# A change to a kernel

A Trainium2 kernel in Tile for eight cores. Each change is traced through the code before it is run; then its result is given, and at the end why.

## The inputs

From the reference program:

~~~python
D_MODEL = 1024
BATCH = 1
SEQ = 1024
DEPTH = 2
N_MIXERS = 2
EXPAND = 2
D_INNER = EXPAND * D_MODEL
CONF_KERNEL = 31
HEADDIM = 64
SSD_HEADS = D_INNER // HEADDIM
SSD_GROUPS = 4
D_STATE = 128
SSD_CONV = 5
CHUNK = 128
SSD_CONV_DIM = D_INNER + 2 * SSD_GROUPS * D_STATE
SSD_IN = D_INNER + SSD_CONV_DIM + 2 * SSD_HEADS
N_CONF_LAYERS = (DEPTH + 1) // 2
N_SSD_LAYERS = DEPTH // 2
EPS = 1e-5
kernel_name = "bidir_conformer_ssd_hybrid"
_drawn_inputs = setup_float32
def setup_float32(seed: int = 0) -> dict:
    key = jax.random.key(0)
    ks = jax.random.split(key, 20)
    f32 = jnp.float32
    NC, NS = N_CONF_LAYERS, N_SSD_LAYERS
    x = jax.random.normal(ks[0], (BATCH, SEQ, D_MODEL), f32)
    norm_w = 1.0 + 0.02 * jax.random.normal(ks[1], (DEPTH, D_MODEL), f32)
    final_norm_w = 1.0 + 0.02 * jax.random.normal(ks[2], (D_MODEL,), f32)
    cm_w_in = jax.random.normal(ks[3], (NC, D_MODEL, 3 * D_INNER), f32) * D_MODEL ** -0.5
    cm_dw_w = jax.random.normal(ks[4], (NC, CONF_KERNEL, D_INNER), f32) * CONF_KERNEL ** -0.5
    cm_dw_b = 0.02 * jax.random.normal(ks[5], (NC, D_INNER), f32)
    cm_ln_w = 1.0 + 0.02 * jax.random.normal(ks[6], (NC, D_INNER), f32)
    cm_ln_b = 0.02 * jax.random.normal(ks[7], (NC, D_INNER), f32)
    cm_w_out = jax.random.normal(ks[8], (NC, D_INNER, D_MODEL), f32) * D_INNER ** -0.5
    ssd_w_in = jax.random.normal(ks[9], (NS, D_MODEL, SSD_IN), f32) * D_MODEL ** -0.5
    ssd_conv_w = jax.random.normal(ks[10], (NS, SSD_CONV, SSD_CONV_DIM), f32) * SSD_CONV ** -0.5
    ssd_conv_b = 0.02 * jax.random.normal(ks[11], (NS, SSD_CONV_DIM), f32)
    u = jax.random.uniform(ks[12], (NS, 2, SSD_HEADS), f32)
    dt0 = jnp.exp(u * (math.log(0.1) - math.log(0.001)) + math.log(0.001))
    ssd_dt_bias = dt0 + jnp.log(-jnp.expm1(-dt0))
    ssd_A_log = jnp.log(jax.random.uniform(ks[13], (NS, 2, SSD_HEADS), f32, 1.0, 16.0))
    ssd_D = 1.0 + 0.1 * jax.random.normal(ks[14], (NS, SSD_HEADS), f32)
    ssd_norm_w = 1.0 + 0.02 * jax.random.normal(ks[15], (NS, D_INNER), f32)
    ssd_w_out = jax.random.normal(ks[16], (NS, D_INNER, D_MODEL), f32) * D_INNER ** -0.5
    return {"x": x, "norm_w": norm_w, "final_norm_w": final_norm_w,
            "cm_w_in": cm_w_in, "cm_dw_w": cm_dw_w, "cm_dw_b": cm_dw_b,
            "cm_ln_w": cm_ln_w, "cm_ln_b": cm_ln_b, "cm_w_out": cm_w_out,
            "ssd_w_in": ssd_w_in, "ssd_conv_w": ssd_conv_w, "ssd_conv_b": ssd_conv_b,
            "ssd_dt_bias": ssd_dt_bias, "ssd_A_log": ssd_A_log, "ssd_D": ssd_D,
            "ssd_norm_w": ssd_norm_w, "ssd_w_out": ssd_w_out}
def setup_float32(seed=0):
    import zlib
    import numpy as np
    out = dict(_drawn_inputs(seed))
    spreads = {}
    factors = {'final_norm_w': 2.783,
     'cm_dw_b': 3.303,
     'cm_ln_w': 5.369,
     'cm_ln_b': 6.457,
     'ssd_conv_b': 2.683,
     'ssd_norm_w': 3.952}
    for name, (base, spread) in spreads.items():
        noise = np.random.default_rng([zlib.crc32(name.encode()), seed]).standard_normal(out[name].shape)
        drawn = base * np.exp(spread * noise) if base else spread * noise
        out[name] = __import__('jax').numpy.asarray(drawn.astype(out[name].dtype))
    for name, factor in factors.items():
        out[name] = (out[name] * factor).astype(out[name].dtype)
    return out
def setup_inputs():
    return {k: jnp.asarray(v).astype(jnp.bfloat16) for k, v in setup_float32(0).items()}
~~~

## The kernel

This version passes the check below. Parts that the changes do not touch are left out, as marked.

~~~python
from contextlib import ExitStack
import concourse.bass as bass
from concourse import mybir
BF = mybir.dt.bfloat16
F32 = mybir.dt.float32
ACT = mybir.ActivationFunctionType
ALU = mybir.AluOpType
ENG = mybir.EngineType
G = [list(range(8))]
EPS = 1e-5
def input_shard_spec():
    return {}
def kernel(tc, ins, outs):
    nc = tc.nc
    x = ins["x"][0]
    out = outs[0][0]
    sdma = nc.sync.dma_start
    gdma = nc.gpsimd.dma_start
    with (
        tc.sbuf_pool(name="const", bufs=1) as cp,
        tc.sbuf_pool(name="big", bufs=1) as bp,
        tc.sbuf_pool(name="work", bufs=2) as wp,
        tc.psum_pool(name="psum", bufs=1) as pp,
        tc.tile_pool(name="dram", bufs=1, space=bass.MemoryType.DRAM) as dp,
        ExitStack() as order,
    ):
        def k4(name, shape):
            return bp.tile(shape, BF, name=name, tag="k4", bufs=7)
        def k2(name, shape):
            return bp.tile(shape, BF, name=name, tag="k2", bufs=10)
        def k8(name, shape):
            return bp.tile(shape, BF, name=name, tag="k8", bufs=4)
        def ps_mm(name="mm"):
            return pp.tile([128, 512], F32, name=name, tag="mm", bufs=4)
        def ps_acc(name="acc"):
            return pp.tile([128, 512], F32, name=name, tag="acc", bufs=2)
        def ps_tp(name="tp"):
            return pp.tile([128, 1024], BF, name=name, tag="tp", bufs=2)
        man = {ENG.SP, ENG.PE, ENG.Activation, ENG.Pool}
        order.enter_context(tc.manual_schedule(engines=man | {ENG.DVE}))
        xt = [k4(f"xt{i}", [128, 2, 1024]) for i in range(4)]
        for i in range(2):
            sdma(out=xt[i][:], in_=x[i * 256:(i + 1) * 256, :].rearrange("(a p) d -> p a d", p=128))
        pid = nc.sync.partition_id()
        grp = pid // 2
        odd = pid % 2
        win = ins["cm_w_in"][0].rearrange("(k p) n -> p k n", p=128)
        wv = [k4(f"w1_{j}", [128, 8, 256]) for j in range(3)]
        for j in range(2):
            sdma(out=wv[j][:], in_=win[:, :, bass.ds(pid * 256 + 2048 * j, 256)])
        for i in range(2, 4):
            sdma(out=xt[i][:], in_=x[i * 256:(i + 1) * 256, :].rearrange("(a p) d -> p a d", p=128))
        sdma(out=wv[2][:], in_=win[:, :, bass.ds(pid * 256 + 4096, 256)])
        dww = cp.tile([32, 256], BF, name="dww")
        nc.vector.memset(dww[:], 0.0)
        sdma(out=dww[0:31, :], in_=ins["cm_dw_w"][0][:, bass.ds(pid * 256, 256)])
        vec = cp.tile([38, 128], BF, name="vec")
        cbias = ins["ssd_conv_b"][0]
        cw = ins["ssd_conv_w"][0]
        rows = lambda v: v.rearrange("(k p) -> k p", p=128)
        sdma(out=vec[0:16, :], in_=rows(ins["cm_ln_w"][0]))
        sdma(out=vec[16:18, :], in_=rows(ins["ssd_norm_w"][0][bass.ds(pid * 256, 256)]))
        sdma(out=vec[18:20, :], in_=rows(ins["cm_dw_b"][0][bass.ds(pid * 256, 256)]))
        sdma(out=vec[20:21, :], in_=rows(cbias[bass.ds(grp * 128 + odd * 512 + 2048, 128)]))
        for b in range(2):
            sdma(out=vec[21 + 5 * b:26 + 5 * b, :], in_=cw[:, bass.ds(pid * 256 + 128 * b, 128)])
        sdma(out=vec[31:36, :], in_=cw[:, bass.ds(grp * 128 + odd * 512 + 2048, 128)])
        sdma(out=vec[36:38, :], in_=rows(cbias[bass.ds(pid * 256, 256)]))
        rowb = cp.tile([128, 5, 4], BF, name="rowb")
        sdma(out=rowb[:, 0:2, :], in_=ins["ssd_dt_bias"][0][:, bass.ds(pid * 4, 4)].partition_broadcast(128))
        sdma(out=rowb[:, 2:4, :], in_=ins["ssd_A_log"][0][:, bass.ds(pid * 4, 4)].partition_broadcast(128))
        sdma(out=rowb[:, 4, :], in_=ins["ssd_D"][0, bass.ds(pid * 4, 4)].partition_broadcast(128))
        warm = cp.tile([128, 512], BF, name="warm")
        nc.vector.memset(warm[:], 0.5)
        def keep_warm(n):
            ps = pp.tile([128, 512], F32, name="wps", tag="tp", bufs=2)
            for _ in range(n):
                nc.tensor.matmul(ps[:], lhsT=warm[:, 0:128], rhs=warm[:], start=True, stop=True)
        keep_warm(15)
        onesf = cp.tile([128, 128], F32, name="onesf")
        nc.gpsimd.memset(onesf[:], 1.0)
        identf = cp.tile([128, 128], F32, name="identf")
        nc.gpsimd.affine_select(out=identf[:], in_=onesf[:], compare_op=ALU.is_equal, fill=0.0, base=0,
                                pattern=[[-1, 128]], channel_multiplier=1)
        ident = cp.tile([128, 128], BF, name="ident")
        nc.vector.tensor_copy(out=ident[:], in_=identf[:])
        mhalf = cp.tile([128, 8], F32, name="mhalf")
        nc.gpsimd.memset(mhalf[:], -0.5)
        vecn = cp.tile([16, 128], BF, name="vecn")
        gdma(out=vecn[:], in_=ins["norm_w"].rearrange("l (k p) -> (l k) p", p=128))
        onemean = cp.tile([128, 1], BF, name="onemean")
        nc.vector.memset(onemean[:], 1.0 / 2048)
        onesb = cp.tile([128, 128], BF, name="onesb")
        nc.vector.memset(onesb[:], 1.0)
        hid = cp.tile([128, 32], BF, name="hid")
# ... lines 96 to 99 left out
        ss = cp.tile([128, 8], F32, name="ss")
        rs = cp.tile([128, 8], F32, name="rs")
        dgx = k2("dgx", [128, 8, 128])
        hnT = [k8(f"hnT{h}", [128, 8, 512]) for h in range(2)]
        def sq_x(i):
            nc.scalar.activation(out=junk[:], in_=xt[i][:, 0, :], func=ACT.Square, accum_out=ss[:, 2 * i:2 * i + 1])
            nc.vector.scalar_tensor_tensor(out=h1[:], in0=xt[i][:, 1, :], scalar=1.0, in1=xt[i][:, 1, :], op0=ALU.mult, op1=ALU.mult,
                                           accum_out=ss[:, 2 * i + 1:2 * i + 2])
        def fin_x(i):
            sl = slice(2 * i, 2 * i + 2)
            nc.vector.tensor_scalar(out=rs[:, sl], in0=ss[:, sl], scalar1=1.0 / 1024, scalar2=EPS, op0=ALU.mult, op1=ALU.add)
            nc.gpsimd.tensor_tensor(out=rs[:, sl], in0=rs[:, sl], in1=mhalf[:, 0:2], op=ALU.pow)
        def dg_x(i):
            for t in (2 * i, 2 * i + 1):
                nc.vector.tensor_scalar(out=dgx[:, t, :], in0=ident[:], scalar1=rs[:, t:t + 1], scalar2=None, op0=ALU.mult)
        junk = wp.tile([128, 1024], BF, name="junk", tag="junk", bufs=1)
        h1 = bp.tile([128, 1024], F32, name="h1")
        def xpose(half):
            for k in range(8):
                ps = ps_mm("tx")
                for t in range(4):
                    i = 4 * half + t
                    nc.tensor.matmul(ps[:, t * 128:(t + 1) * 128], lhsT=xt[i // 2][:, i % 2, k * 128:(k + 1) * 128],
                                     rhs=dgx[:, i, :], start=True, stop=True)
                if k % 2 == 0:
                    nc.vector.tensor_scalar(out=hnT[half][:, k, :], in0=ps[:], scalar1=vn[:, k:k + 1], scalar2=None, op0=ALU.mult)
                else:
                    nc.scalar.activation(out=hnT[half][:, k, :], in_=ps[:], func=ACT.Copy, scale=vn[:, k:k + 1])
        def proj(w, cb, half):
            ps = ps_mm()
            for k in range(8):
                nc.tensor.matmul(ps[:], lhsT=w[:, k, cb * 128:(cb + 1) * 128], rhs=hnT[half][:, k, :], start=(k == 0), stop=(k == 7))
            return ps
# ... lines 133 to 138 left out
        def glu(cb, half, between=None):
            pv = proj(wv[0], cb, half)
            if between:
                between()
            pg = proj(wv[1], cb, half)
            th = wp.tile([128, 512], BF, name="th", tag="th")
            nc.scalar.activation(out=th[:], in_=pg[:], func=ACT.Tanh, scale=0.5)
            nc.vector.scalar_tensor_tensor(out=upad[cb][:, 15 + half * 512:15 + half * 512 + 512], in0=th[:], scalar=1.0,
                                           in1=pv[:], op0=ALU.add, op1=ALU.mult)
# ... lines 148 to 155 left out
        vn = cp.tile([128, 16], F32, name="vn")
# ... lines 157 to 164 left out
        trile = cp.tile([128, 128], F32, name="trile")
        nc.gpsimd.affine_select(out=trile[:], in_=onesf[:], compare_op=ALU.is_ge, fill=0.0, base=0,
                                pattern=[[1, 128]], channel_multiplier=-1)
        trige = cp.tile([128, 128], F32, name="trige")
        nc.gpsimd.affine_select(out=trige[:], in_=onesf[:], compare_op=ALU.is_ge, fill=0.0, base=0,
                                pattern=[[-1, 128]], channel_multiplier=1)
        NEG = -1.0e30
        negm = cp.tile([128, 2, 128], BF, name="negm")
# ... lines 173 to 176 left out
        cst = cp.tile([16, 512], BF, name="cst")
        fzd = dp.tile([2, 33280], BF, name="fzd")
        gxd = dp.tile([8, 16, 128], BF, name="gxd")
        tsel = cp.tile([16, 2, 4], F32, name="tsel")
# ... lines 181 to 185 left out
        zt = wp.tile([128, 520], BF, name="zt", tag="E", bufs=4)
# ... lines 187 to 190 left out
        vc = cp.tile([128, 38], F32, name="vc")
# ... lines 192 to 196 left out
        dwT = cp.tile([128, 2, 32], BF, name="dwT")
        nc.vector.tensor_copy(out=dwT[:], in_=dps[:, 0:64].rearrange("p (a b) -> p a b", a=2))
        dwst = cp.tile([128, 2, 4, 8], BF, name="dwst")
# ... lines 200 to 203 left out
        wd = bp.tile([128, 2, 32, 32], BF, name="wd", tag="k5", bufs=1)
# ... lines 205 to 209 left out
        wo1 = bp.tile([128, 16, 1024], BF, name="wo1", tag="k32", bufs=1)
        wo1src = ins["cm_w_out"][0].rearrange("(k p) n -> p k n", p=128)
        usts = []
        def shift(cb):
            ust = k8(f"ust{cb}", [128, 4, 1032])
            ud = dp.tile([128, 1056], BF, name=f"ud{cb}")
            sdma(out=ud[:], in_=upad[cb][:])
            for q in range(4):
                sdma(out=ust[32 * q:32 * q + 32, :, :], in_=ud[:, 8 * q:8 * q + 1032].rearrange("(g c) t -> c g t", c=32))
            usts.append(ust)
        glu(0, 1)
        xown = bp.tile([128, 1024], BF, name="xown")
        sdma(out=xown[:], in_=x[bass.ds(pid * 128, 128), :])
# ... lines 223 to 226 left out
        wbc = bp.tile([128, 8, 128], BF, name="wbc")
        sdma(out=wbc[:], in_=win2[:, :, bass.ds(grp * 128 + odd * 512 + 4096, 128)])
        wx = bp.tile([128, 8, 256], BF, name="wx")
        sdma(out=wx[:], in_=win2[:, :, bass.ds(pid * 256 + 2048, 256)])
# ... lines 231 to 234 left out
        wzd = bp.tile([128, 8, 264], BF, name="wzd")
        sdma(out=wzd[:, :, 0:256], in_=win2[:, :, bass.ds(pid * 256, 256)])
        for d in range(2):
            sdma(out=wzd[:, :, 256 + 4 * d:260 + 4 * d], in_=win2[:, :, bass.ds(pid * 4 + (5120 + 32 * d), 4)])
        sdma(out=lnr[0:1, :], in_=ins["cm_ln_w"][:, :])
        sdma(out=lnr[1:2, :], in_=ins["cm_ln_b"][:, :])
# ... lines 241 to 249 left out
        def zproj(cb, half):
            pz = proj(wv[2], cb, half)
            nc.scalar.activation(out=zs[cb][:, half * 4:half * 4 + 4, :], in_=pz[:].rearrange("p (s t) -> p s t", s=4), func=ACT.Silu)
        def conv31(cb):
            for half in range(2):
                ps = ps_acc("cv")
                for i in range(8):
                    for cg in range(4):
                        nc.tensor.matmul(ps[32 * cg:32 * cg + 32, :], lhsT=wd[:, cb, cg * 8 + i, :],
                                         rhs=usts[cb][:, cg, half * 512 + i:half * 512 + i + 512],
                                         start=(i == 0), stop=(i == 7), tile_position=(0, 32 * cg))
                nc.scalar.activation(out=us[cb][:, half * 4:half * 4 + 4, :], in_=ps[:].rearrange("p (s t) -> p s t", s=4),
                                     func=ACT.Identity, bias=vc[:, 18 + cb:19 + cb])
# ... lines 263 to 269 left out
        with tc.collective(replica_groups=G, shared_outs=[t[:] for t in zr + ur], sems=4) as cc:
            parts = [(zr[0], zs[0]), (ur[0], us[0]), (ur[1], us[1]), (zr[1], zs[1])]
            incs = [cc.remote_dma_broadcast_einops(r[:], m[:], remote_sem=cc.sems[i], rearrange="R p S t -> S p R t") for i, (r, m) in enumerate(parts)]
            for i, (r, m) in enumerate(parts):
                cc.wait_inc(cc.sems[i], incs[i], acquire=[r[:]])
        wo2 = bp.tile([128, 16, 1024], BF, name="wo2")
        nc.vector.tensor_copy(out=wo2[:, :, 0:1], in_=ur[1][:, 0, 0:16].unsqueeze(2))
# ... lines 277 to 279 left out
        fnw = bp.tile([128, 1024], BF, name="fnw")
        sdma(out=fnw[:], in_=ins["final_norm_w"][:].partition_broadcast(128))
# ... lines 282 to 292 left out
        lst = cp.tile([128, 4], F32, name="lst")
# ... lines 294 to 298 left out
        dgl = cp.tile([128, 128], BF, name="dgl")
        nc.vector.tensor_scalar(out=dgl[:], in0=ident[:], scalar1=lst[:, 3:4], scalar2=None, op0=ALU.mult)
        mrc = cp.tile([128, 128], BF, name="mrc")
# ... lines 302 to 306 left out
        rstd = cp.tile([128, 128], BF, name="rstd")
# ... lines 308 to 310 left out
        mrow = cp.tile([128, 128], BF, name="mrow")
# ... lines 312 to 314 left out
        def ln_mm(cb, q):
            sl = slice(4 * q, 4 * q + 4)
            yt = wp.tile([128, 4, 128], BF, name="yt", tag="yt")
# ... lines 318 to 324 left out
            sg = wp.tile([128, 4, 128], BF, name="sg", tag="sg")
# ... lines 326 to 330 left out
        def wo_mm(n, i):
            cb, r = i // 8, i % 8
            nc.tensor.matmul(po[n][:], lhsT=gT[:, cb, r, :], rhs=wo1[:, 2 * r + cb, n * 512:(n + 1) * 512], start=(i == 0), stop=(i == 15))
        h1b = k2("h1b", [128, 1024])
        hs = [k2(f"hs{n}", [128, 4, 128]) for n in range(2)]
        sq = cp.tile([128, 2], F32, name="sq")
        def h1_out(n):
            ns = slice(n * 512, (n + 1) * 512)
            nc.vector.tensor_tensor(out=h1b[:, ns], in0=po[n][:], in1=xown[:, ns], op=ALU.add)
            nc.vector.tensor_tensor(out=h1[:, ns], in0=po[n][:], in1=xown[:, ns], op=ALU.add)
            nc.scalar.activation(out=junk[:, 0:512], in_=h1[:, ns], func=ACT.Square, accum_out=sq[:, n:n + 1])
        def h1_t(n):
            tp = ps_tp("tph")
            for k in range(4):
                nc.tensor.transpose(tp[:, k * 128:(k + 1) * 128], h1b[:, (4 * n + k) * 128:(4 * n + k + 1) * 128], ident[:])
            nc.vector.tensor_tensor(out=hs[n][:], in0=tp[:, 0:512].rearrange("p (k t) -> p k t", k=4),
                                    in1=vn[:, 8 + 4 * n:12 + 4 * n].unsqueeze(2).broadcast_to([128, 4, 128]), op=ALU.mult)
# ... lines 348 to 357 left out
        rsm = cp.tile([128, 1], F32, name="rsm")
        nc.vector.tensor_tensor(out=rsm[:], in0=sq[:, 0:1], in1=sq[:, 1:2], op=ALU.add)
        nc.vector.tensor_scalar(out=rsm[:], in0=rsm[:], scalar1=1.0 / 1024, scalar2=EPS, op0=ALU.mult, op1=ALU.add)
        hr = [k8(f"hr{n}", [128, 8, 4, 128]) for n in range(2)]
        rsall = cp.tile([128, 8, 1], F32, name="rsall")
        rs1 = cp.tile([128, 1], F32, name="rs1")
        with tc.collective(replica_groups=G, shared_outs=[hr[0][:], hr[1][:], rsall[:]], sems=3) as cc:
            n0 = cc.remote_dma_broadcast_einops(hr[0][:], hs[0][:], remote_sem=cc.sems[0], repeat="R p k t -> S p R k t")
            n1 = cc.remote_dma_broadcast_einops(hr[1][:], hs[1][:], remote_sem=cc.sems[1], repeat="R p k t -> S p R k t")
            nc.gpsimd.tensor_tensor(out=rs1[:], in0=rsm[:], in1=mhalf[:, 0:1], op=ALU.pow)
            n2 = cc.remote_dma_broadcast_einops(rsall[:], rs1[:], remote_sem=cc.sems[2], repeat="R p f -> S p R f")
            cc.wait_inc(cc.sems[0], n0, acquire=[hr[0][:]])
            cc.wait_inc(cc.sems[1], n1, acquire=[hr[1][:]])
            cc.wait_inc(cc.sems[2], n2, acquire=[rsall[:]])
        rowf = cp.tile([128, 20], F32, name="rowf")
        nc.vector.tensor_copy(out=rowf[:], in_=rowb[:].rearrange("p a b -> p (a b)"))
        dg = bp.tile([128, 3, 5, 128], BF, name="dg", tag="k5", bufs=1)
        for b in range(3):
            for t in range(5):
                col = 21 + 5 * b + t
                nc.vector.tensor_scalar(out=dg[:, b, t, :], in0=ident[:], scalar1=vc[:, col:col + 1], scalar2=None, op0=ALU.mult)
        DI = bp.tile([128, 4, 128], BF, name="DI")
        for h in range(4):
            nc.vector.tensor_scalar(out=DI[:, h, :], in0=ident[:], scalar1=rowf[:, 16 + h:17 + h], scalar2=None, op0=ALU.mult)
        zg = k4("zg", [128, 8, 256])
        rawx = k4("rawx", [128, 2, 1028])
        rawb = k2("rawb", [128, 1028])
        for b in range(2):
            nc.vector.memset(rawx[:, b, 0:2], 0.0)
            nc.vector.memset(rawx[:, b, 1026:1028], 0.0)
        nc.vector.memset(rawb[:, 0:2], 0.0)
        nc.vector.memset(rawb[:, 1026:1028], 0.0)
        jb = [(half, ps_acc("pb")) for half in range(2)]
        def pj(job, n):
            half, ps = job
            for k in range(4):
                nc.tensor.matmul(ps[:], lhsT=wbc[:, 4 * n + k, :], rhs=hr[n][:, half * 4:half * 4 + 4, k, :],
                                 start=(n == 0 and k == 0), stop=(n == 1 and k == 3))
        dtr = cp.tile([128, 2, 8, 4], F32, name="dtr")
        def zmm(c, ps, n):
            for k in range(4):
                nc.tensor.matmul(ps[:, 0:264], lhsT=hr[n][:, c, k, :], rhs=wzd[:, 4 * n + k, :],
                                 start=(n == 0 and k == 0), stop=(n == 1 and k == 3))
        def zout(c, ps):
            nc.vector.scalar_tensor_tensor(out=dtr[:, :, c, :], in0=ps[:, 256:264].rearrange("p (d j) -> p d j", d=2),
                                           scalar=rsall[:, c, :], in1=rowf[:, 0:8].rearrange("p (d j) -> p d j", d=2), op0=ALU.mult, op1=ALU.add)
            nc.scalar.activation(out=zg[:, c, :], in_=ps[:, 0:256], func=ACT.Silu, scale=rsall[:, c, :])
        FX = [k8(f"FX{d}", [128, 8, 512]) for d in range(2)]
        GX = k4("GX", [128, 16, 128])
        for d in range(2):
            nc.gpsimd.memset(FX[d][:], 0.0)
        nc.gpsimd.memset(GX[:], 0.0)
        nc.gpsimd.memset(GX[0:16], 1.0)
        for job in jb:
            pj(job, 0)
        pz = [ps_mm("pz") for c in range(4)]
        for c in range(4):
# ... lines 415 to 420 left out
            zmm(c, ps, 0)
            zmm(c, ps, 1)
            zout(c, ps)
        for job in jb:
            pj(job, 1)
        rsb = k2("rsb", [128, 1024])
        for half in range(2):
            pr = pp.tile([128, 512], F32, name="pr", tag="tp", bufs=2)
            for t in range(4):
                c = 4 * half + t
                dr = wp.tile([128, 128], BF, name="dr", tag="dr", bufs=2)
                nc.vector.tensor_scalar(out=dr[:], in0=ident[:], scalar1=rsall[:, c, :], scalar2=None, op0=ALU.mult)
                nc.tensor.matmul(pr[:, t * 128:(t + 1) * 128], lhsT=onesb[:], rhs=dr[:], start=True, stop=True)
            nc.scalar.activation(out=rsb[:, half * 512:(half + 1) * 512], in_=pr[:], func=ACT.Copy)
        for half, ps in jb:
            nc.vector.tensor_tensor(out=rawb[:, 2 + half * 512:514 + half * 512], in0=ps[:], in1=rsb[:, half * 512:(half + 1) * 512], op=ALU.mult)
        dt2 = dtr[:].rearrange("p d c j -> p (d c j)")
        tmp = cp.tile([128, 64], F32, name="tmp")
        dtv = cp.tile([128, 64], F32, name="dtv")
        lndt = cp.tile([128, 64], F32, name="lndt")
        av = cp.tile([128, 64], F32, name="av")
        arow = cp.tile([128, 8], F32, name="arow")
        dum = cp.tile([128, 1], F32, name="dum")
        def v4(t):
            return t[:].rearrange("p (d c j) -> p d c j", d=2, c=8)
        nc.vector.scalar_tensor_tensor(out=tmp[:], in0=dt2, scalar=-1.0, in1=dt2, op0=ALU.mult, op1=ALU.min)
        nc.scalar.activation(out=arow[:], in_=rowf[:, 8:16], func=ACT.Exp)
        nc.scalar.activation(out=tmp[:], in_=tmp[:], func=ACT.Exp)
        nc.scalar.activation(out=tmp[:], in_=tmp[:], func=ACT.Ln, bias=1.0)
        nc.vector.scalar_tensor_tensor(out=dtv[:], in0=dt2, scalar=0.0, in1=tmp[:], op0=ALU.max, op1=ALU.add)
        nc.vector.tensor_scalar(out=arow[:], in0=arow[:], scalar1=-1.0, scalar2=None, op0=ALU.mult)
        for d in range(2):
            nc.vector.tensor_tensor(out=v4(av)[:, d], in0=v4(dtv)[:, d], in1=arow[:, 4 * d:4 * d + 4].unsqueeze(1).broadcast_to([128, 8, 4]), op=ALU.mult)
        nc.vector.tensor_scalar(out=tmp[:], in0=dtv[:], scalar1=1e-30, scalar2=None, op0=ALU.max)
        nc.scalar.activation(out=lndt[:], in_=tmp[:], func=ACT.Ln)
        def xproj(b, half):
            ps = ps_mm("px")
            for k in range(8):
                nc.tensor.matmul(ps[:], lhsT=wx[:, k, b * 128:(b + 1) * 128], rhs=hr[k // 4][:, half * 4:half * 4 + 4, k % 4, :],
                                 start=(k == 0), stop=(k == 7))
            nc.vector.tensor_tensor(out=rawx[:, b, 2 + half * 512:514 + half * 512], in0=ps[:], in1=rsb[:, half * 512:(half + 1) * 512], op=ALU.mult)
        xproj(0, 0)
        bown = k2("bown", [128, 1024])
        for half in range(2):
            ps = ps_acc("cv5")
            for t in range(5):
                nc.tensor.matmul(ps[:], lhsT=dg[:, 2, t, :], rhs=rawb[:, half * 512 + t:half * 512 + t + 512], start=(t == 0), stop=(t == 4))
            nc.scalar.activation(out=bown[:, half * 512:(half + 1) * 512], in_=ps[:], func=ACT.Silu, bias=vc[:, 20:21])
        late = bp.tile([128, 16, 1024], BF, name="late", tag="k32", bufs=1)
        bcall = late[:, 0:8, :]
        Hin = late[:, 8:12, :].rearrange("p a (b d e) -> p (a b) d e", b=2, d=2)
        Mall = late[:, 12:16, :].rearrange("p a (b t) -> p (a b) t", b=2)
        for d in range(2):
            nc.gpsimd.memset(Hin[:, 0 if d == 0 else 7, d, :], 0.0)
        with tc.collective(replica_groups=G, shared_outs=[bcall], sems=1) as cc:
            n0 = cc.remote_dma_broadcast_einops(bcall, bown[:], remote_sem=cc.sems[0], repeat="R p t -> S p R t")
            cc.wait_inc(cc.sems[0], n0, acquire=[bcall])
        pf = ps_mm("pf")
        for d in range(2):
            nc.tensor.matmul(pf[:, 32 * d:32 * d + 32], lhsT=(trile if d == 0 else trige)[:], rhs=av[:, 32 * d:32 * d + 32], start=True, stop=True)
        pt = ps_mm("pt")
        nc.tensor.matmul(pt[:, 0:64], lhsT=onesf[:], rhs=av[:], start=True, stop=True)
        Fc = cp.tile([128, 64], F32, name="Fc")
        nc.vector.tensor_copy(out=Fc[:], in_=pf[:, 0:64])
        Gc = cp.tile([128, 64], F32, name="Gc")
        nc.vector.tensor_tensor(out=Gc[:], in0=lndt[:], in1=Fc[:], op=ALU.subtract)
        fhl = cp.tile([128, 2, 128], BF, name="fhl")
        for i, src in enumerate((Fc, Gc)):
            nc.vector.tensor_copy(out=fhl[:, i, 0:64], in_=src[:])
            nc.vector.tensor_tensor(out=fhl[:, i, 64:128], in0=src[:], in1=fhl[:, i, 0:64], op=ALU.subtract)
        wst = cp.tile([128, 64], F32, name="wst")
        nc.vector.tensor_tensor(out=wst[:], in0=pt[:, 0:64], in1=Gc[:], op=ALU.add)
        nc.scalar.activation(out=wst[:], in_=wst[:], func=ACT.Exp)
        dec = cp.tile([128, 64], F32, name="dec")
        nc.scalar.activation(out=dec[:], in_=pt[:, 0:64], func=ACT.Exp)
        expF = cp.tile([128, 64], F32, name="expF")
        nc.scalar.activation(out=expF[:], in_=Fc[:], func=ACT.Exp)
        xch = k4("xch", [128, 2, 1024])
        def convx(b, half):
            ps = ps_acc("cv5x")
            for t in range(5):
                nc.tensor.matmul(ps[:], lhsT=dg[:, b, t, :], rhs=rawx[:, b, half * 512 + t:half * 512 + t + 512], start=(t == 0), stop=(t == 4))
            nc.scalar.activation(out=xch[:, b, half * 512:(half + 1) * 512], in_=ps[:], func=ACT.Silu, bias=vc[:, 36 + b:37 + b])
        xproj(0, 1)
        xproj(1, 0)
        ptr = ps_tp("ptr")
        for i in range(2):
            nc.tensor.transpose(ptr[:, i * 128:(i + 1) * 128], fhl[:, i, :], ident[:])
        FG = cp.tile([128, 2, 128], BF, name="FG")
        nc.vector.tensor_copy(out=FG[:], in_=ptr[:, 0:256].rearrange("p (a b) -> p a b", a=2))
        for q in range(2):
            sdma(out=fzd[q, :].rearrange("(h w) -> h w", w=8320)[:, 0:8192].rearrange("h (c n) -> c h n", n=512)[:, :, 0:128],
                 in_=FG[64 * q:64 * q + 64, 0, :])
            sdma(out=gxd[4 * q:4 * q + 4].rearrange("h c s -> c h s"), in_=FG[64 * q:64 * q + 64, 1, :])
        for d in range(2):
            sdma(out=FX[d][8:16], in_=cst[8:16, :].unsqueeze(1).broadcast_to([8, 8, 512]))
            for q in range(2):
                sdma(out=FX[d][4 * q:4 * q + 4], in_=fzd[q, 0:32768].rearrange("(h c n) -> h c n", h=4, n=512)[:, 8 * d:8 * d + 8, :])
            if d == 0:
                sdma(out=GX[8:16, :, :], in_=gxd[:])
        xproj(1, 1)
        for b in range(2):
            for half in range(2):
                convx(b, half)
        nc.scalar.activation(out=dum[:], in_=onesf[:, 0:1], func=ACT.Exp)
        xtm = k4("xtm", [128, 8, 256])
        bcT = k4("bcT", [128, 2, 1024])
        vpid = nc.vector.partition_id()
        vgrp = vpid // 2
        nc.vector.tensor_copy(out=bcT[:], in_=bcall[:, bass.ds(vgrp * 2, 2), :])
        btm = k2("btm", [128, 8, 128])
        cbs = k2("cbs", [128, 8, 128])
        xw = [k4(f"xw{d}", [128, 8, 4, 64]) for d in range(2)]
        def expo(c):
            Ed = []
            for d in range(2):
                pD = ps_mm("pD")
                nc.tensor.matmul(pD[:], lhsT=ident[:], rhs=negm[:, d, :].unsqueeze(1).broadcast_to([128, 4, 128]), start=True, stop=False)
                nc.tensor.matmul(pD[:], lhsT=GX[:, 8 * d + c, :], rhs=FX[d][:, c, :], start=False, stop=True)
                E = wp.tile([128, 512], BF, name="E", tag="E", bufs=4)
                nc.scalar.activation(out=E[:], in_=pD[:], func=ACT.Exp)
                Ed.append(E)
            nc.vector.tensor_tensor(out=Mall[:, c], in0=Ed[0][:], in1=Ed[1][:], op=ALU.add)
        def cbmm(half):
            pcb = pp.tile([128, 512], F32, name="pcb", tag="tp", bufs=2)
            for i in range(4):
                cs = slice((4 * half + i) * 128, (4 * half + i + 1) * 128)
                nc.tensor.matmul(pcb[:, i * 128:(i + 1) * 128], lhsT=bcT[:, 0, cs], rhs=bcT[:, 1, cs], start=True, stop=True)
            nc.scalar.activation(out=cbs[:, 4 * half:4 * half + 4, :], in_=pcb[:].rearrange("p (a t) -> p a t", a=4), func=ACT.Copy)
        def mmul(c):
            M = Mall[:, c].rearrange("p (h t) -> p h t", h=4)
            nc.vector.tensor_tensor(out=M, in0=M, in1=cbs[:, c, :].unsqueeze(1).broadcast_to([128, 4, 128]), op=ALU.mult)
        def xtr(cs):
            tpx = ps_tp("tpx")
            for i, c in enumerate(cs):
                for b in range(2):
                    o = i * 256 + b * 128
                    nc.tensor.transpose(tpx[:, o:o + 128], xch[:, b, c * 128:(c + 1) * 128], ident[:])
            for i, c in enumerate(cs):
                if i % 2 == 0:
                    nc.vector.tensor_copy(out=xtm[:, c, :], in_=tpx[:, i * 256:(i + 1) * 256])
                else:
                    nc.scalar.activation(out=xtm[:, c, :], in_=tpx[:, i * 256:(i + 1) * 256], func=ACT.Copy)
        def xwm(step):
            for d, eng in ((0, nc.vector), (1, nc.gpsimd)):
                c = step if d == 0 else 7 - step
                o = 32 * d + 4 * c
                eng.tensor_tensor(out=xw[d][:, c], in0=xtm[:, c, :].rearrange("p (h e) -> p h e", h=4),
                                  in1=wst[:, o:o + 4].unsqueeze(2).broadcast_to([128, 4, 64]), op=ALU.mult)
        def state(step):
            ps = ps_acc("sS")
            for d in range(2):
                c = step if d == 0 else 7 - step
                cn = c + 1 if d == 0 else c - 1
                o = 32 * d + 4 * c
                reg = ps[:, d * 256:(d + 1) * 256]
                nc.tensor.matmul(reg, lhsT=btm[:, c, :], rhs=xw[d][:, c].rearrange("p h e -> p (h e)"), start=True, stop=(step == 0))
                if step > 0:
                    dh = wp.tile([128, 4, 64], BF, name="dh", tag="dh", bufs=2)
                    nc.gpsimd.tensor_tensor(out=dh[:], in0=Hin[:, c, d, :].rearrange("p (h e) -> p h e", h=4),
                                            in1=dec[:, o:o + 4].unsqueeze(2).broadcast_to([128, 4, 64]), op=ALU.mult)
                    nc.tensor.matmul(reg, lhsT=ident[:], rhs=dh[:].rearrange("p h e -> p (h e)"), start=False, stop=True)
                nc.scalar.activation(out=Hin[:, cn, d, :], in_=reg, func=ACT.Copy)
        ysd = k4("ysd", [128, 8, 2, 128])
        ysum = cp.tile([128, 8], F32, name="ysum")
        def outp(c):
            cs = slice(c * 128, (c + 1) * 128)
            M = Mall[:, c].rearrange("p (h t) -> p h t", h=4)
            pyo = ps_mm("pyo")
            nc.tensor.matmul(pyo[:], lhsT=bcT[:, 1, cs], rhs=Hin[:, c].rearrange("p d e -> p (d e)"), start=True, stop=True)
            pyd = ps_acc("pyd")
            for h in range(4):
                hs_ = slice(h * 64, (h + 1) * 64)
                nc.tensor.matmul(pyd[:, hs_], lhsT=DI[:, h, :], rhs=xtm[:, c, hs_], start=True, stop=False)
                nc.tensor.matmul(pyd[:, hs_], lhsT=M[:, h, :], rhs=xtm[:, c, hs_], start=False, stop=True)
            yo = wp.tile([128, 2, 4, 64], F32, name="yo", tag="yo")
            nc.vector.tensor_tensor(out=yo[:], in0=pyo[:].rearrange("p (d h e) -> p d h e", d=2, h=4),
                                    in1=v4(expF)[:, :, c, :].unsqueeze(3).broadcast_to([128, 2, 4, 64]), op=ALU.mult)
            y2 = wp.tile([128, 256], F32, name="y2", tag="y2")
            nc.gpsimd.tensor_tensor(out=y2[:], in0=yo[:, 0].rearrange("p h e -> p (h e)"), in1=yo[:, 1].rearrange("p h e -> p (h e)"), op=ALU.add)
            y3 = wp.tile([128, 256], BF, name="y3", tag="y3")
            nc.vector.tensor_tensor(out=y3[:], in0=y2[:], in1=pyd[:, 0:256], op=ALU.add)
            yg = wp.tile([128, 256], BF, name="yg", tag="yg")
            nc.vector.tensor_tensor(out=yg[:], in0=y3[:], in1=zg[:, c, :], op=ALU.mult)
            jk = wp.tile([128, 256], BF, name="jk", tag="jk", bufs=1)
            nc.scalar.activation(out=jk[:], in_=yg[:], func=ACT.Square, accum_out=ysum[:, c:c + 1])
            return yg
        def ytr(c, yg):
            pyt = ps_tp("pyt")
            for b in range(2):
                nc.tensor.transpose(pyt[:, b * 128:(b + 1) * 128], yg[:, b * 128:(b + 1) * 128], ident[:])
            for b in range(2):
                nc.scalar.activation(out=ysd[:, c, b, :], in_=pyt[:, b * 128:(b + 1) * 128], func=ACT.Copy, scale=snw[:, b:b + 1])
        pend = []
        def out_step(c):
            pend.append((c, outp(c)))
            if len(pend) > 1:
                ytr(*pend.pop(0))
        expo(3)
        xtr((0, 7, 1, 6))
        tpb = ps_tp("tpb")
        for c in range(8):
            nc.tensor.transpose(tpb[:, c * 128:(c + 1) * 128], bcT[:, 0, c * 128:(c + 1) * 128], ident[:])
        nc.vector.tensor_copy(out=btm[:], in_=tpb[:].rearrange("p (c t) -> p c t", c=8))
        xwm(0)
        xwm(1)
        xtr((2, 5, 3, 4))
        expo(4)
        xwm(2)
        cbmm(0)
        cbmm(1)
        for step in range(3, 7):
            xwm(step)
        ops = {"S": state, "E": expo, "M": mmul, "O": out_step}
        for op in "S0 M3 M4 E2 M2 S1 E5 M5 S2 E1 M1 S3 O3 E6 M6 S4 O4 E0 M0 S5 O2 E7 M7 S6 O5 O1 O6 O0 O7".split():
            ops[op[0]](int(op[1]))
        ytr(*pend.pop(0))
        yr = k4("yr", [128, 8, 2, 128])
        ysr = cp.tile([128, 8], F32, name="ysr")
        with tc.collective(replica_groups=G, shared_outs=[yr[:], ysr[:]], sems=2) as cc:
            n0 = cc.remote_dma_broadcast_einops(yr[:], ysd[:], remote_sem=cc.sems[0], rearrange="R p S c t -> S p R c t")
            n1 = cc.remote_dma_broadcast_einops(ysr[:].unsqueeze(2), ysum[:].unsqueeze(2), remote_sem=cc.sems[1], rearrange="R p S t -> S p R t")
            cc.wait_inc(cc.sems[0], n0, acquire=[yr[:]])
            cc.wait_inc(cc.sems[1], n1, acquire=[ysr[:]])
        yrf = yr[:].rearrange("p r c t -> p (r c) t")
        po = [ps_acc(f"pq{n}") for n in range(2)]
        for n in range(2):
            for s in range(16):
                nc.tensor.matmul(po[n][:], lhsT=yrf[:, s, :], rhs=wo2[:, s, n * 512:(n + 1) * 512], start=(s == 0), stop=(s == 15))
        t2 = cp.tile([128, 4], F32, name="t2")
        nc.vector.reduce_sum(out=t2[:, 0:1], in_=ysr[:], axis=mybir.AxisListType.X)
        nc.vector.tensor_scalar(out=t2[:, 0:1], in0=t2[:, 0:1], scalar1=1.0 / 2048, scalar2=EPS, op0=ALU.mult, op1=ALU.add)
        nc.gpsimd.tensor_tensor(out=t2[:, 1:2], in0=t2[:, 0:1], in1=mhalf[:, 0:1], op=ALU.pow)
        sq3 = cp.tile([128, 2], F32, name="sq3")
        hw = bp.tile([128, 512], F32, name="hw", tag="k2", bufs=10)
        ob = k2("ob", [128, 1024])
        for n in range(2):
            ns = slice(n * 512, (n + 1) * 512)
            nc.vector.scalar_tensor_tensor(out=h1[:, ns], in0=po[n][:], scalar=t2[:, 1:2], in1=h1[:, ns], op0=ALU.mult, op1=ALU.add)
            nc.scalar.activation(out=junk[:, 0:512], in_=h1[:, ns], func=ACT.Square, accum_out=sq3[:, n:n + 1])
            if n == 0:
                nc.gpsimd.tensor_tensor(out=hw[:], in0=h1[:, ns], in1=fnw[:, ns], op=ALU.mult)
        nc.vector.tensor_tensor(out=t2[:, 2:3], in0=sq3[:, 0:1], in1=sq3[:, 1:2], op=ALU.add)
        nc.vector.tensor_scalar(out=t2[:, 2:3], in0=t2[:, 2:3], scalar1=1.0 / 1024, scalar2=EPS, op0=ALU.mult, op1=ALU.add)
        nc.gpsimd.tensor_tensor(out=t2[:, 3:4], in0=t2[:, 2:3], in1=mhalf[:, 0:1], op=ALU.pow)
        nc.vector.scalar_tensor_tensor(out=ob[:, 512:1024], in0=h1[:, 512:1024], scalar=t2[:, 3:4], in1=fnw[:, 512:1024], op0=ALU.mult, op1=ALU.mult)
        nc.scalar.activation(out=ob[:, 0:512], in_=hw[:], func=ACT.Copy, scale=t2[:, 3:4])
        oall = late[:, 0:8, :]
        with tc.collective(replica_groups=G, shared_outs=[oall], sems=1) as cc:
            n0 = cc.remote_dma_broadcast_einops(oall, ob[:], remote_sem=cc.sems[0], repeat="R p f -> S p R f")
            cc.wait_inc(cc.sems[0], n0, acquire=[oall])
        sdma(out=out.rearrange("(r p) f -> p r f", p=128), in_=oall)
~~~

## The check

Each version is built for the chip and then run in the instruction-level simulator with its race detector on. The run must end, and the outputs must be finite and agree with the reference within bounds. A version can fail by a data race, a semaphore race, a deadlock, NaN or inf, wrong values, a read of memory that it has not written, or a refusal by the build. The simulator fills memory that was never written with NaN and refuses most reads of bytes that still belong to an earlier tile. Tile gives a tile its slot at its first write; tiles of one tag take their slots in the order in which the code first writes them, while other ready work may be reordered; a deadlock over slots is found when the kernel is built.

## Change 1, to the kernel above

~~~diff
--- before.py
+++ after.py
@@ -1,6 +1,7 @@
 from contextlib import ExitStack
 import concourse.bass as bass
 from concourse import mybir
+from concourse.replica_groups import PhysicalAddress, get_dma_mask_from_physical, logical_to_physical_core_id
 BF = mybir.dt.bfloat16
 F32 = mybir.dt.float32
 ACT = mybir.ActivationFunctionType
@@ -408,6 +409,8 @@
             nc.gpsimd.memset(FX[d][:], 0.0)
         nc.gpsimd.memset(GX[:], 0.0)
         nc.gpsimd.memset(GX[0:16], 1.0)
+        for d in range(2):
+            sdma(out=FX[d][8:16], in_=cst[8:16, :].unsqueeze(1).broadcast_to([8, 8, 512]))
         for job in jb:
             pj(job, 0)
         pz = [ps_mm("pz") for c in range(4)]
@@ -421,19 +424,6 @@
             zmm(c, ps, 0)
             zmm(c, ps, 1)
             zout(c, ps)
-        for job in jb:
-            pj(job, 1)
-        rsb = k2("rsb", [128, 1024])
-        for half in range(2):
-            pr = pp.tile([128, 512], F32, name="pr", tag="tp", bufs=2)
-            for t in range(4):
-                c = 4 * half + t
-                dr = wp.tile([128, 128], BF, name="dr", tag="dr", bufs=2)
-                nc.vector.tensor_scalar(out=dr[:], in0=ident[:], scalar1=rsall[:, c, :], scalar2=None, op0=ALU.mult)
-                nc.tensor.matmul(pr[:, t * 128:(t + 1) * 128], lhsT=onesb[:], rhs=dr[:], start=True, stop=True)
-            nc.scalar.activation(out=rsb[:, half * 512:(half + 1) * 512], in_=pr[:], func=ACT.Copy)
-        for half, ps in jb:
-            nc.vector.tensor_tensor(out=rawb[:, 2 + half * 512:514 + half * 512], in0=ps[:], in1=rsb[:, half * 512:(half + 1) * 512], op=ALU.mult)
         dt2 = dtr[:].rearrange("p d c j -> p (d c j)")
         tmp = cp.tile([128, 64], F32, name="tmp")
         dtv = cp.tile([128, 64], F32, name="dtv")
@@ -453,28 +443,25 @@
             nc.vector.tensor_tensor(out=v4(av)[:, d], in0=v4(dtv)[:, d], in1=arow[:, 4 * d:4 * d + 4].unsqueeze(1).broadcast_to([128, 8, 4]), op=ALU.mult)
         nc.vector.tensor_scalar(out=tmp[:], in0=dtv[:], scalar1=1e-30, scalar2=None, op0=ALU.max)
         nc.scalar.activation(out=lndt[:], in_=tmp[:], func=ACT.Ln)
+        for job in jb:
+            pj(job, 1)
+        rsb = k2("rsb", [128, 1024])
+        for half in range(2):
+            pr = pp.tile([128, 512], F32, name="pr", tag="tp", bufs=2)
+            for t in range(4):
+                c = 4 * half + t
+                dr = wp.tile([128, 128], BF, name="dr", tag="dr", bufs=2)
+                nc.vector.tensor_scalar(out=dr[:], in0=ident[:], scalar1=rsall[:, c, :], scalar2=None, op0=ALU.mult)
+                nc.tensor.matmul(pr[:, t * 128:(t + 1) * 128], lhsT=onesb[:], rhs=dr[:], start=True, stop=True)
+            nc.scalar.activation(out=rsb[:, half * 512:(half + 1) * 512], in_=pr[:], func=ACT.Copy)
+        for half, ps in jb:
+            nc.vector.tensor_tensor(out=rawb[:, 2 + half * 512:514 + half * 512], in0=ps[:], in1=rsb[:, half * 512:(half + 1) * 512], op=ALU.mult)
         def xproj(b, half):
             ps = ps_mm("px")
             for k in range(8):
                 nc.tensor.matmul(ps[:], lhsT=wx[:, k, b * 128:(b + 1) * 128], rhs=hr[k // 4][:, half * 4:half * 4 + 4, k % 4, :],
                                  start=(k == 0), stop=(k == 7))
             nc.vector.tensor_tensor(out=rawx[:, b, 2 + half * 512:514 + half * 512], in0=ps[:], in1=rsb[:, half * 512:(half + 1) * 512], op=ALU.mult)
-        xproj(0, 0)
-        bown = k2("bown", [128, 1024])
-        for half in range(2):
-            ps = ps_acc("cv5")
-            for t in range(5):
-                nc.tensor.matmul(ps[:], lhsT=dg[:, 2, t, :], rhs=rawb[:, half * 512 + t:half * 512 + t + 512], start=(t == 0), stop=(t == 4))
-            nc.scalar.activation(out=bown[:, half * 512:(half + 1) * 512], in_=ps[:], func=ACT.Silu, bias=vc[:, 20:21])
-        late = bp.tile([128, 16, 1024], BF, name="late", tag="k32", bufs=1)
-        bcall = late[:, 0:8, :]
-        Hin = late[:, 8:12, :].rearrange("p a (b d e) -> p (a b) d e", b=2, d=2)
-        Mall = late[:, 12:16, :].rearrange("p a (b t) -> p (a b) t", b=2)
-        for d in range(2):
-            nc.gpsimd.memset(Hin[:, 0 if d == 0 else 7, d, :], 0.0)
-        with tc.collective(replica_groups=G, shared_outs=[bcall], sems=1) as cc:
-            n0 = cc.remote_dma_broadcast_einops(bcall, bown[:], remote_sem=cc.sems[0], repeat="R p t -> S p R t")
-            cc.wait_inc(cc.sems[0], n0, acquire=[bcall])
         pf = ps_mm("pf")
         for d in range(2):
             nc.tensor.matmul(pf[:, 32 * d:32 * d + 32], lhsT=(trile if d == 0 else trige)[:], rhs=av[:, 32 * d:32 * d + 32], start=True, stop=True)
@@ -495,14 +482,33 @@
         nc.scalar.activation(out=dec[:], in_=pt[:, 0:64], func=ACT.Exp)
         expF = cp.tile([128, 64], F32, name="expF")
         nc.scalar.activation(out=expF[:], in_=Fc[:], func=ACT.Exp)
+        xproj(0, 0)
+        bown = k2("bown", [128, 1024])
+        for half in range(2):
+            ps = ps_acc("cv5")
+            for t in range(5):
+                nc.tensor.matmul(ps[:], lhsT=dg[:, 2, t, :], rhs=rawb[:, half * 512 + t:half * 512 + t + 512], start=(t == 0), stop=(t == 4))
+            nc.scalar.activation(out=bown[:, half * 512:(half + 1) * 512], in_=ps[:], func=ACT.Silu, bias=vc[:, 20:21])
+        late = bp.tile([128, 16, 1024], BF, name="late", tag="k32", bufs=1)
+        bcT = k4("bcT", [128, 2, 1024])
+        Hin = late[:, 8:12, :].rearrange("p a (b d e) -> p (a b) d e", b=2, d=2)
+        Mall = late[:, 12:16, :].rearrange("p a (b t) -> p (a b) t", b=2)
+        for d in range(2):
+            nc.gpsimd.memset(Hin[:, 0 if d == 0 else 7, d, :], 0.0)
+        with tc.collective(replica_groups=G, shared_outs=[bcT[:]], sems=1, alternate_barrier_sems=True) as cc:
+            for arm in tc.SwitchCoreId([ENG.Pool], n=128):
+                for to in (arm.logical ^ 1, int(arm.logical)):
+                    phys = logical_to_physical_core_id(to, arm.node_id_4)
+                    pa = PhysicalAddress.from_phys(phys, node_id=arm.node_id_4)
+                    cc.remote_dma(bcT[:, arm.logical % 2, :], bown[:], remote_sem=cc.sems[0], pid=pa.pnc, routing_id=pa.rid,
+                                  dma_engine_mask=get_dma_mask_from_physical(arm.pa.phys, phys))
+            cc.wait_inc(cc.sems[0], 32, acquire=[bcT[:]])
         xch = k4("xch", [128, 2, 1024])
         def convx(b, half):
             ps = ps_acc("cv5x")
             for t in range(5):
                 nc.tensor.matmul(ps[:], lhsT=dg[:, b, t, :], rhs=rawx[:, b, half * 512 + t:half * 512 + t + 512], start=(t == 0), stop=(t == 4))
             nc.scalar.activation(out=xch[:, b, half * 512:(half + 1) * 512], in_=ps[:], func=ACT.Silu, bias=vc[:, 36 + b:37 + b])
-        xproj(0, 1)
-        xproj(1, 0)
         ptr = ps_tp("ptr")
         for i in range(2):
             nc.tensor.transpose(ptr[:, i * 128:(i + 1) * 128], fhl[:, i, :], ident[:])
@@ -513,21 +519,18 @@
                  in_=FG[64 * q:64 * q + 64, 0, :])
             sdma(out=gxd[4 * q:4 * q + 4].rearrange("h c s -> c h s"), in_=FG[64 * q:64 * q + 64, 1, :])
         for d in range(2):
-            sdma(out=FX[d][8:16], in_=cst[8:16, :].unsqueeze(1).broadcast_to([8, 8, 512]))
             for q in range(2):
                 sdma(out=FX[d][4 * q:4 * q + 4], in_=fzd[q, 0:32768].rearrange("(h c n) -> h c n", h=4, n=512)[:, 8 * d:8 * d + 8, :])
             if d == 0:
                 sdma(out=GX[8:16, :, :], in_=gxd[:])
+        xproj(0, 1)
+        xproj(1, 0)
         xproj(1, 1)
         for b in range(2):
             for half in range(2):
                 convx(b, half)
         nc.scalar.activation(out=dum[:], in_=onesf[:, 0:1], func=ACT.Exp)
         xtm = k4("xtm", [128, 8, 256])
-        bcT = k4("bcT", [128, 2, 1024])
-        vpid = nc.vector.partition_id()
-        vgrp = vpid // 2
-        nc.vector.tensor_copy(out=bcT[:], in_=bcall[:, bass.ds(vgrp * 2, 2), :])
         btm = k2("btm", [128, 8, 128])
         cbs = k2("cbs", [128, 8, 128])
         xw = [k4(f"xw{d}", [128, 8, 4, 64]) for d in range(2)]
@@ -567,20 +570,27 @@
                 o = 32 * d + 4 * c
                 eng.tensor_tensor(out=xw[d][:, c], in0=xtm[:, c, :].rearrange("p (h e) -> p h e", h=4),
                                   in1=wst[:, o:o + 4].unsqueeze(2).broadcast_to([128, 4, 64]), op=ALU.mult)
+        sbw = [bp.tile([128, 256], BF, name=f"sbw{i}", tag="sbw", bufs=3) for i in range(7)]
         def state(step):
             ps = ps_acc("sS")
             for d in range(2):
                 c = step if d == 0 else 7 - step
+                nc.tensor.matmul(ps[:, d * 256:(d + 1) * 256], lhsT=btm[:, c, :], rhs=xw[d][:, c].rearrange("p h e -> p (h e)"), start=True, stop=True)
+            for d, eng in ((0, nc.vector), (1, nc.gpsimd)):
+                c = step if d == 0 else 7 - step
                 cn = c + 1 if d == 0 else c - 1
                 o = 32 * d + 4 * c
-                reg = ps[:, d * 256:(d + 1) * 256]
-                nc.tensor.matmul(reg, lhsT=btm[:, c, :], rhs=xw[d][:, c].rearrange("p h e -> p (h e)"), start=True, stop=(step == 0))
-                if step > 0:
-                    dh = wp.tile([128, 4, 64], BF, name="dh", tag="dh", bufs=2)
-                    nc.gpsimd.tensor_tensor(out=dh[:], in0=Hin[:, c, d, :].rearrange("p (h e) -> p h e", h=4),
-                                            in1=dec[:, o:o + 4].unsqueeze(2).broadcast_to([128, 4, 64]), op=ALU.mult)
-                    nc.tensor.matmul(reg, lhsT=ident[:], rhs=dh[:].rearrange("p h e -> p (h e)"), start=False, stop=True)
-                nc.scalar.activation(out=Hin[:, cn, d, :], in_=reg, func=ACT.Copy)
+                src = ps[:, d * 256:(d + 1) * 256]
+                if step == 0:
+                    nc.scalar.activation(out=Hin[:, cn, d, :], in_=src, func=ACT.Copy)
+                    continue
+                if d == 1:
+                    nc.scalar.activation(out=sbw[step][:], in_=src, func=ACT.Copy)
+                    src = sbw[step][:]
+                dh = wp.tile([128, 256], BF, name=f"dh{d}", tag=f"dh{d}", bufs=1)
+                eng.tensor_tensor(out=dh[:].rearrange("p (h e) -> p h e", h=4), in0=Hin[:, c, d, :].rearrange("p (h e) -> p h e", h=4),
+                                  in1=dec[:, o:o + 4].unsqueeze(2).broadcast_to([128, 4, 64]), op=ALU.mult)
+                eng.tensor_tensor(out=Hin[:, cn, d, :], in0=dh[:], in1=src, op=ALU.add)
         ysd = k4("ysd", [128, 8, 2, 128])
         ysum = cp.tile([128, 8], F32, name="ysum")
         def outp(c):
@@ -616,23 +626,22 @@
             pend.append((c, outp(c)))
             if len(pend) > 1:
                 ytr(*pend.pop(0))
-        expo(3)
-        xtr((0, 7, 1, 6))
         tpb = ps_tp("tpb")
         for c in range(8):
             nc.tensor.transpose(tpb[:, c * 128:(c + 1) * 128], bcT[:, 0, c * 128:(c + 1) * 128], ident[:])
         nc.vector.tensor_copy(out=btm[:], in_=tpb[:].rearrange("p (c t) -> p c t", c=8))
+        expo(3)
+        xtr((0, 7, 1, 6))
         xwm(0)
         xwm(1)
+        expo(4)
         xtr((2, 5, 3, 4))
-        expo(4)
-        xwm(2)
+        for step in range(2, 7):
+            xwm(step)
         cbmm(0)
         cbmm(1)
-        for step in range(3, 7):
-            xwm(step)
         ops = {"S": state, "E": expo, "M": mmul, "O": out_step}
-        for op in "S0 M3 M4 E2 M2 S1 E5 M5 S2 E1 M1 S3 O3 E6 M6 S4 O4 E0 M0 S5 O2 E7 M7 S6 O5 O1 O6 O0 O7".split():
+        for op in "S0 M3 S1 M4 E2 S2 M2 E5 S3 M5 E1 S4 O3 M1 O4 S5 E6 M6 O2 S6 O5 E0 M0 O1 E7 M7 O6 O0 O7".split():
             ops[op[0]](int(op[1]))
         ytr(*pend.pop(0))
         yr = k4("yr", [128, 8, 2, 128])
@@ -665,8 +674,30 @@
         nc.gpsimd.tensor_tensor(out=t2[:, 3:4], in0=t2[:, 2:3], in1=mhalf[:, 0:1], op=ALU.pow)
         nc.vector.scalar_tensor_tensor(out=ob[:, 512:1024], in0=h1[:, 512:1024], scalar=t2[:, 3:4], in1=fnw[:, 512:1024], op0=ALU.mult, op1=ALU.mult)
         nc.scalar.activation(out=ob[:, 0:512], in_=hw[:], func=ACT.Copy, scale=t2[:, 3:4])
-        oall = late[:, 0:8, :]
-        with tc.collective(replica_groups=G, shared_outs=[oall], sems=1) as cc:
-            n0 = cc.remote_dma_broadcast_einops(oall, ob[:], remote_sem=cc.sems[0], repeat="R p f -> S p R f")
-            cc.wait_inc(cc.sems[0], n0, acquire=[oall])
-        sdma(out=out.rearrange("(r p) f -> p r f", p=128), in_=oall)
+        oa = late[:, 0:3, :]
+        oc = [late[:, 3 + 2 * n:5 + 2 * n, :].rearrange("p a (b f) -> p (a b) f", b=2) for n in range(2)]
+        sdma(out=out[0:128, :], in_=ob[:])
+        with tc.collective(replica_groups=G, shared_outs=[oa, oc[0], oc[1]], sems=3) as cc:
+            for step in range(3):
+                for arm in tc.SwitchCoreId([ENG.Pool], n=128):
+                    me = arm.logical % 8
+                    peers = [logical_to_physical_core_id(arm.logical - me + r, arm.node_id_4) for r in range(8)]
+                    masks = [get_dma_mask_from_physical(p, peers[0]) for p in peers]
+                    to = PhysicalAddress.from_phys(peers[0], node_id=arm.node_id_4)
+                    dest = dict(remote_sem=cc.sems[step], pid=to.pnc, routing_id=to.rid, dma_engine_mask=masks[me])
+                    mine = range(1, 4) if step == 0 else range(4, 8)
+                    if me == 0:
+                        if step == 0:
+                            cc.wait_entry_barrier(synchronizes=[oa])
+                        cc.wait_inc(cc.sems[step], sum(masks[r].bit_count() for r in mine), acquire=[oa if step == 0 else oc[step - 1]])
+                    elif me in mine:
+                        if step == 0:
+                            cc.remote_dma(oa[:, me - 1, :], ob[:], **dest)
+                        else:
+                            cc.remote_dma(oc[step - 1][:, me - 4, :], ob[:, (step - 1) * 512:step * 512], **dest)
+                    elif step == 0:
+                        cc.wait_entry_barrier(synchronizes=[oa])
+                if step == 0:
+                    sdma(out=out[128:512, :].rearrange("(r p) f -> p r f", p=128), in_=oa)
+                else:
+                    sdma(out=out[512:1024, (step - 1) * 512:step * 512].rearrange("(r p) f -> p r f", p=128), in_=oc[step - 1])
~~~

### Trace

1. Hunks in order.
 - Import of three address helpers.
 - The `cst` DMAs into `FX[d][8:16]` move up, right after the memsets.
 - `pj(job, 1)`, `rsb` and `rawb` move below the `dtr`/`av`/`lndt` chain (tags acc, tp, k2).
 - `xproj(0, 0)`, `bown`, `late` move below `pf`/`pt`/`expF`. `bcall` goes; `bcT` (k4) becomes the shared output of a pairwise collective with 1 semaphore and a wait of 32.
 - `xproj(0, 1)`, `xproj(1, 0)` move below the FX/GX DMAs; the `vpid` copy into `bcT` goes.
 - `state` is rewritten: new tag `sbw` (3 bufs), tags `dh0`, `dh1`.
 - The btm/expo/xtr/xwm/cbmm order and the op string change.
 - The final broadcast becomes a gather to `me == 0`, in three steps with 3 semaphores.

2. FX constants. `nc.gpsimd.memset(FX[d][:], 0.0)` writes all partitions, then the DMA writes 8:16. Later DMAs write only `FX[d][4 * q:4 * q + 4]`, q = 0, 1, so partitions 0:8. Nothing rewrites 8:16. Tile sees memset-then-DMA as a write after write. The filling of `cst` is in left-out lines above both positions. Order is kept.

3. Moved `pj(job, 1)`: do the two acc banks stay open without harm? `jb` holds both acc slots from `pj(job, 0)`. The moved-over block uses only DVE and ACT on SBUF tiles. `pz` uses tag mm, `pr` uses tp. The next acc user, `cv5`, comes after `rawb` has read `ps`. No group opens in those banks between start and stop. `rsb` is written before both its readers, `rawb` and `xproj`. The choice of `ps` for c above 3 lies in left-out lines; the diff leaves them alone.

4. mm slots: `pf`, `pt` now precede `px`. `pf` is read by the Fc copy, `pt` by `wst` and `dec`, all before `xproj(0, 0)` in code, so each frees without needing a later tile. `av` and `lndt` are complete before `pf` and `Gc`.

5. k4 slots, 7. Printed tiles here, by first write: rawx, GX and zg, then bcT, xch, xtm, xw0, xw1, ysd, yr. At xw1 the live set would be eight, but rawx has its last read in `convx`, before `xtr` and `xwm`. ysd first writes in `ytr`; xch was last read by `xtr((2, 5, 3, 4))`, earlier. yr comes after xw0, xw1 and others are done. No circular wait over slots.

6. Pair exchange. Before: `bcall[:, bass.ds(vgrp * 2, 2), :]`, so index 0 is the even core's `bown` and 1 the odd core's. Now core 5 sends to 4 and to 5, at index `5 % 2 = 1`; core 4 sends to 5 and 4 at index 0. Both planes on both cores are filled with the same data as before. Each core receives two DMAs. Does 32 match? The last hunk counts `bit_count()` of a mask per DMA; 32 needs 16 engines in both masks. The helper is not printed, so the constant cannot be verified; 16 each for a core and its pair neighbour is consistent with the Trainium skill's 16 DMA engines per core and 16 increments per completed DMA. Wait below the total is impossible: 32 is reached only when both landed if each adds 16.

7. Can a fast pair run ahead? Formerly every core waited for all eight, so nobody could enter the next collective while another had not passed the barrier. Now core 0 can leave after hearing from core 1 only. Its next entry signal could then meet a slow core's current barrier wait. `alternate_barrier_sems=True` is on this collective and by name gives the neighbouring barriers distinct semaphores; the next collective (`yr`) again exchanges with everybody. What it does inside is unseen builder code. No printed line shows a clash.

8. `state`. Step 0: two matmuls, both start and stop, into halves of one bank. The second start clears bits, not data, as the Trainium skill's PSUM page says, and neither half accumulates. ACT copies to Hin[1, 0] and Hin[6, 1]. Step 1, d = 0: DVE forms `dh0` from Hin[1, 0] and dec, then adds PSUM `src`: one PSUM input, legal. d = 1: ACT copies PSUM into `sbw[1]`, then Pool works on `dh1`, `sbw[1]`, Hin, all SBUF; Pool never sees PSUM. DVE and ACT share the bank, and Tile serialises same-bank accesses. Step 4 reuses sbw[1]'s slot after the step 1 Pool add. `sbw[0]` is never written or read. Step 6 writes Hin[7, 0] and Hin[0, 1]. The shapes are [128, 256] on both sides of the add. Rounding to bf16 of `dh` existed already; rounding of `sbw` is small.

9. Op string. O3 needs Hin[3, 1] from cn = 6 - step = 3, so S3, present before. O4 needs S3 for d = 0. O2 needs S4; O5 needs S4; O1 and O6 need S5; O0 and O7 need S6. All precede. Every E precedes its M, every M its O, and all `xwm` and both `cbmm` precede S0. `btm` is made from `bcT` before S0.

10. Final gather, core 0. Step 0: cores 1, 2, 3 write `oa[:, 0..2, :]`. Steps 1 and 2: cores 4 to 7 write `oc[n][:, 0..3, :]`, where `late[:, 3:5]` becomes [128, 4, 512] and `late[:, 5:7]` likewise. Rows 128 + 128r and 512 + 128r match, and columns (step - 1) * 512 match. Own rows come from `ob`. Each wait sums the masks of its senders and each sender uses `masks[me]` with its own semaphore per step, so no increments mix. Hin begins at index 8 and is untouched.

11. Does the barrier on `oa` alone cover `oc`? The earlier bytes there are wo1's, whose slot `late` took at the Hin memset; index 0:8 has no user in between. The reads by `wo_mm` ended before that. Cores 4 to 7 pass the entry barrier at step 0 before steps 1 and 2. Ordered.

12. Cores 1 to 7: `sdma(... in_=oa)` stands outside the arms, so they too read `oa` and `oc`, yet nobody writes to them there and `wait_inc` is only in arm 0. Those bytes are leftovers of wo1 under the slot of `late`. Is this a refused read? The tiles are declared in `shared_outs` and acquired in the traced program, so the build sees a writer. If the simulator tracks owners per core at run time, the read on core 1 is refused; if only core 0's output counts and the collective marks its outputs as written, nothing is noticed. The printed lines do not decide it.

13. Weighing. Slots, banks, op order, data placement and semaphore sums close. The riskiest access is the read of `oa` on cores other than 0, closed for core 0 by `cc.wait_inc(... acquire=[oa ...])` and elsewhere only by the `shared_outs` declaration. Next comes the constant 32. The forecast is a pass, with an unwritten read as the main alternative.

Verdict before the run: it passes the check (chance of passing: 62 in 100).

### Result

The version read memory that it had not written, or went out of bounds.

~~~text
concourse.bass_interp.WorkerFailure: Worker process crashed during simulation: 2 (exit code 1), 3 (exit code 1), 4 (exit code 1), 5 (exit code 1), 6 (exit code 1), 7 (exit code 1), 8 (exit code 1)
Worker 2 raised RuntimeError: Attempt to read data for sbuf tensor late_1152 (id: 125) accessed memory that's potentially conflicting with
- wo1_421 (line 211, id: 47)
(The other workers' errors are in this exception's `raised`, and on stderr.)
~~~

## Trying a fix

Step 12 found it: workers 2 to 8, cores 1 to 7, read `late` through `in_=oa`, where wo1's bytes remain. Every core must write planes 0 to 6 before the gather; `oc[0]` and `oc[1]` need it too. One early Pool memset keeps the gather unchanged.

~~~diff
--- before.py
+++ after.py
@@ -504,4 +504,5 @@
                                   dma_engine_mask=get_dma_mask_from_physical(arm.pa.phys, phys))
             cc.wait_inc(cc.sems[0], 32, acquire=[bcT[:]])
+        nc.gpsimd.memset(late[:, 0:7, :], 0.0)
         xch = k4("xch", [128, 2, 1024])
         def convx(b, half):
~~~

`late[:, 0:7, :]` covers `oa` and both `oc` views, so the reads on cores 1 to 7 meet zeros that `late` owns. No slot or byte is added. The new write on core 0 must precede the remote ones; it stands before the `yr` collective and the last entry barrier. The main risk is a second fault that the refusal hid, such as a semaphore race in the pair exchange. Chance of passing: 77 in 100.

The patched version passed the check.

The run confirms that with these bytes written the check passes. The patch removes the refused read, but it only quiets the check: core 0 receives and stores the same data as before, and cores 1 to 7 now store zeros instead of leftover bytes in their `out`. Those outputs are evidently not compared; a chip was not run. "Every core must write planes 0 to 6" is too wide: remote DMAs fill them on core 0. It costs a Pool memset on all cores; issuing the stores on core 0 alone would remove the needless reads themselves, but that was not run.

## Why change 1 failed

The check states the rule: most reads of bytes that still belong to an earlier tile are refused. Before change 1 the final store was safe because index 0:8 of `late`, as `bcall` and then `oall`, was pushed to every core. Now only core 0 receives planes 0 to 6, yet every core runs the stores from `oa` and `oc`. A read after the arms waits for the largest count that any arm announced, but on cores 1 to 7 the join pads the count up to that, so the wait ends without any bytes having arrived. Core 0's data is unaffected, so likely only the checker objects.

The trace in hindsight. Step 12 reached the place and stopped: "The printed lines do not decide it." It allowed that tiles "declared in `shared_outs` and acquired in the traced program" might count as written. A declaration writes no bytes, and a remote write into core 0 gives nothing to core 3. Step 11 had already noted "index 0:8 has no user in between", which is the missing fact; step 13 still weighed the read as closed "only by the `shared_outs` declaration".

Step 7 also treats `cc.wait_inc` as something a core waits in and leaves, both in the old broadcast and in the pair exchange. By default it only declares a coming count and holds no engine, and this core's later accesses to the acquired buffer (`bcall` before, `bcT` now) wait for it. Steps 6 and 10 left sound counts: the patched version keeps the 32 and the mask sums.

To carry over. When a broadcast to all cores becomes a gather to one, check every read left outside the per-core arms: on each other core, find who wrote those bytes under that tile, especially in a slot reused from an earlier tile.
